# A change to a kernel

A Trainium2 kernel in Tile. Each change is traced through the code before it is run; then its result is given, and at the end why.

## The inputs

From the reference program:

~~~python
D_MODEL = 1024
BATCH = 1
SEQ = 256
DEPTH = 2
MIX_WIDTH = D_MODEL
M_HEADS = 4
M_HEAD_DIM = (MIX_WIDTH // 2) // M_HEADS
M_WIDTH = M_HEADS * M_HEAD_DIM
A_HEADS = 8
A_HEAD_DIM = (MIX_WIDTH - M_WIDTH) // A_HEADS
A_WIDTH = A_HEADS * A_HEAD_DIM
D_FF = 4 * D_MODEL
CONV_WIDTH = 5
M_CHUNK = 64
DILATED_PATTERNS = ((128, 1), (512, 4), (2048, 16))
BAND_BLOCK = 64
ROPE_THETA = 10000.0
NORM_EPS = 1e-6
NEG_INF = -1e30
IN_SPLITS = (M_WIDTH, M_WIDTH, M_WIDTH, M_WIDTH, 2 * M_HEADS, 2 * M_HEADS, A_WIDTH, A_WIDTH, A_WIDTH)
IN_WIDTH = 4 * M_WIDTH + 4 * M_HEADS + 3 * A_WIDTH
N_MIXERS = 2
POOL_WINDOWS = (2, 4, 8, 16)
POOL_GROUPS = len(POOL_WINDOWS)
POOL_GROUP_DIM = D_MODEL // POOL_GROUPS
N_HEADS = 16
N_KV_GROUPS = 4
HEADS_PER_GROUP = N_HEADS // N_KV_GROUPS
HEAD_DIM = D_MODEL // N_HEADS
Q_DIM = N_HEADS * HEAD_DIM
KV_DIM = N_KV_GROUPS * HEAD_DIM
N_BRANCHES = 3
IN_PROJ_DIM = Q_DIM + 2 * N_BRANCHES * KV_DIM + N_BRANCHES * N_HEADS
CMP_STRIDE = 16
def setup_inputs(seed=0):
    out = dict(first_inputs(seed))
    for name, value in second_inputs(seed + 1).items():
        if name != "x":
            out[name + "_2"] = value
    return out
def setup_inputs(seed=0):
    import zlib
    import numpy as np
    out = dict(_drawn_inputs(seed))
    spreads = {}
    factors = {'gate_i_b': 8.0,
     'head_norm_g': 3.848,
     'nsa_pe_k_2': 8.0,
     'nsa_w1_k_2': 3.085,
     'nsa_w2_k_2': 3.171,
     'nsa_pe_v_2': 3.909}
    for name, (base, spread) in spreads.items():
        noise = np.random.default_rng([zlib.crc32(name.encode()), seed]).standard_normal(out[name].shape)
        drawn = base * np.exp(spread * noise) if base else spread * noise
        out[name] = __import__('jax').numpy.asarray(drawn.astype(out[name].dtype))
    for name, factor in factors.items():
        out[name] = (out[name] * factor).astype(out[name].dtype)
    return out
~~~

## The kernel

This version passes the check below. Parts that the changes do not touch are left out, as marked.

~~~python
import math
from contextlib import ExitStack
import numpy as np
import concourse.bass as bass
import concourse.tile as tile
from concourse import mybir
from concourse.bass import ds
F32 = mybir.dt.float32
F32R = mybir.dt.float32r
BF16 = mybir.dt.bfloat16
I32 = mybir.dt.int32
AF = mybir.ActivationFunctionType
# ... lines 13 to 15 left out
KT = D // 128
# ... lines 17 to 41 left out
def _consts():
# ... lines 43 to 64 left out
    for g, w in enumerate(POOL_W):
# ... lines 66 to 101 left out
def wload(K, src, kt, n, cut=1):
# ... lines 103 to 109 left out
    K.line = [last] if K.line else []
    return v
def wsplit(K, v, kt, n, perm=None, cut=1):
# ... lines 113 to 116 left out
    for d, (h, l) in [(v[:, q], (hi[:, q], lo[:, q])) for q in part] if perm is None else [
# ... lines 118 to 120 left out
        with behind(K, list(K.hold) + K.hold_at.pop(K.loads - 1, [])):
            nc.scalar.activation(h, d, AF.Copy)
            K.lo.tensor_tensor(l, d, h.bitcast(F32), op=OP.subtract)
    return hi, lo
def behind(K, hold=None):
# ... lines 126 to 135 left out
class W:
    def __init__(self, K, src, kt, n, perm=None, per=None, cut=1):
# ... lines 138 to 140 left out
        for k0 in range(0, kt, per):
            q = min(per, kt - k0)
            self.parts.append(wsplit(K, wload(K, src[:, k0:k0 + q, :], q, n, cut), q, n, perm, cut))
# ... lines 144 to 146 left out
class Packed:
    def __init__(self, ap, per, k0=0, k1=None, n=slice(None)):
        self.ap, self.per, self.k0, self.n = ap, per, k0, n
    def __getitem__(self, at):
        _, k, n = at
        n = self.n if n == slice(None) else n
        b, o = divmod(self.k0 + k.start, self.per)
        q = k.stop - k.start
        if o + q > self.per:
            return Packed(self.ap, self.per, self.k0 + k.start, None, n)
# ... lines 157 to 160 left out
    nc.tensor.matmul(ps, l[0], r[0], start=start, stop=False)
    nc.tensor.matmul(ps, l[0], r[1], start=False, stop=False)
    nc.tensor.matmul(ps, l[1], r[0], start=False, stop=stop)
def bank(K, tag):
    return K.ps.tile([128, 512], F32, name=tag, tag=tag, bufs=K.banks[tag])
def any_bank(K):
    K.flip = not K.flip
    return bank(K, "mm" if K.flip else "mx")
def evac_hl(K, dst_hi, dst_lo, ps):
    return (K.nc.scalar.activation(dst_hi, ps, AF.Copy),
            K.nc.vector.tensor_tensor(dst_lo, ps, dst_hi.bitcast(F32), op=OP.subtract))
def transpose_hl(K, xT, src, t, nk, k0=0):
    for q in range(0, nk, 4):
        n = min(4, nk - q)
        ps = any_bank(K).rearrange("p (a b) -> p a b", a=4)
        for j in range(n):
            K.nc.tensor.transpose(ps[:, j, :], src[:, (q + j) * 128:(q + j + 1) * 128], K.ident)
        last = evac_hl(K, xT[:, k0 + q:k0 + q + n, 0, t * 128:(t + 1) * 128],
                       xT[:, k0 + q:k0 + q + n, 1, t * 128:(t + 1) * 128], ps[:, :n, :])
# ... lines 180 to 183 left out
def row_bc(K, pool, src, n, name=None, tag=None, tile=None):
# ... lines 185 to 188 left out
def rms_factor(K, x, fill=None):
# ... lines 190 to 195 left out
        K.last = [nc.scalar.activation(junk, x[:, h * 512:(h + 1) * 512], AF.Square, accum_out=ss[:, h:h + 1])]
# ... lines 197 to 205 left out
def layer_norm(K, pool, x, g, b, out, fill=None, done=None, hold=()):
# ... lines 207 to 209 left out
    with K.tc.high_priority():
# ... lines 211 to 219 left out
        for h in range(2):
            o = slice(h * 512, (h + 1) * 512)
            last = nc.vector.scalar_tensor_tensor(out[:, o], out[:, o], mv[:, 3:4], b[:, o], op0=OP.mult, op1=OP.add)
            if done is not None:
                done(h)
    return last
def out_rows(K, wo, yT, k0, nk, x, scale=None, ws=None, tiles=(0, 1)):
    ws = ws or [W(K, wo[:, q:q + 2, :], 2, 1024) for q in range(k0, k0 + nk, 2)]
    for t in tiles:
        for h in range(2):
            ps = bank(K, "mm")
            for n, w in enumerate(ws):
                gemm_tm(K, ps, w, h * 512, 512, yT, t, nk=2, k0=k0 + 2 * n, first=n == 0, last=n == len(ws) - 1)
# ... lines 233 to 252 left out
def gemm_cm(K, ps, w, c0, m, xT, nk=KT):
    for k in range(nk):
        mm3(K.nc, ps, w(k, c0, c0 + m), chan(xT, k), k == 0, k == nk - 1)
def gemm_tm(K, ps, w, c0, n, xT, t, nk=KT, k0=0, first=True, last=True):
    for k in range(nk):
        mm3(K.nc, ps, tok(xT, k0 + k, t), w(k, c0, c0 + n), first and k == 0, last and k == nk - 1)
# ... lines 259 to 261 left out
        K.nc.vector.scalar_tensor_tensor(o, o, scale, acc[t][h], op0=OP.mult, op1=OP.add)
# ... lines 263 to 265 left out
def down_chunk(K, acc, w, hT, nk, first, last, tiles=(0, 1)):
# ... lines 267 to 269 left out
def rope_cm(K, pool, ps, cos, sin, perm, out, name="rp", scale=1.0, tag="mm"):
    nc = K.nc
    n = ps.shape[1]
    if tag is None:
        sw = pool.tile([128, n], F32, name=name + "r", tag=name + "r", bufs=2)
        for q in range(4):
            nc.scalar.activation(sw[32 * q:32 * q + 32], ps[32 * (q ^ 1):32 * (q ^ 1) + 32], AF.Copy, scale=scale)
        nc.vector.scalar_tensor_tensor(out, ps, scale, cos, op0=OP.mult, op1=OP.mult)
# ... lines 278 to 281 left out
    nc.scalar.activation(raw, ps, AF.Copy, scale=scale)
# ... lines 283 to 293 left out
def dilated_half(K, pool, cst, qT, kT, v, yT, hq):
# ... lines 295 to 299 left out
    for hh in range(4):
        h = hq * 4 + hh
        pb = 64 * (h % 2)
        ps = bank(K, "acc")
# ... lines 304 to 316 left out
        else:
            nc.scalar.activation(pT, pt, AF.Copy)
# ... lines 319 to 327 left out
def rows_T(K, yT, src, nk, k0, tiles=(0, 1)):
    ps = bank(K, "mx")[:, :nk * 256].rearrange("p (k i) -> p k i", k=nk)
# ... lines 330 to 333 left out
    evac_hl(K, yT[:, k0:k0 + nk, 0, c], yT[:, k0:k0 + nk, 1, c], ps[:, :, c])
def conv_silu(K, pool, ps, taps, out):
    nc = K.nc
    y = pool.tile([128, 256], F32, name="cy", tag="rpr", bufs=2)
    nc.scalar.activation(out, ps, AF.Copy)
    nc.scalar.activation(y, out, AF.Copy, scale=taps(2))
# ... lines 340 to 347 left out
def gate_rows(K, pool, cst, gT, S):
    nc = K.nc
    ps = bank(K, "acc").rearrange("p (a b) -> p a b", a=2)
# ... lines 351 to 358 left out
    R = lambda q: gm if q == M else (ga if q < 4 else gb)[:36, q % 4, :]
    nc.gpsimd.memset(R(FC), 0.0)
    nc.gpsimd.memset(gm, 0.0)
    nc.vector.tensor_copy(R(LI), ps[:36, 0, :])
    nc.vector.tensor_copy(R(TMP2), ps[:36, 1, :])
    nc.scalar.activation(R(TMP), R(TMP2), AF.Abs)
    nc.scalar.activation(R(TMP), R(TMP), AF.Exp, scale=-1.0)
    nc.scalar.activation(R(TMP), R(TMP), AF.Ln, bias=1.0)
    nc.vector.tensor_scalar(R(LF), R(TMP2), 0.0, None, op0=OP.min)
    nc.vector.tensor_tensor(R(LF), R(LF), R(TMP), op=OP.subtract)
    for d in range(2):
        s = slice(32 * d, 32 * d + 4)
        v = (lambda a: a[s]) if d == 0 else (lambda a: a[s][:, ::-1])
        nc.vector.tensor_tensor_scan(v(R(FC)), v(one), v(R(LF)), 0.0, op0=OP.mult, op1=OP.add)
    nc.vector.tensor_tensor(R(G), R(LI), R(FC), op=OP.subtract)
    for d in range(2):
        s = slice(32 * d, 32 * d + 4)
        v = (lambda a: a[s]) if d == 0 else (lambda a: a[s][:, ::-1])
        nc.vector.tensor_tensor_scan(v(R(M)), v(one), v(R(G)), -BIG, op0=OP.mult, op1=OP.max)
    nc.vector.tensor_tensor(R(TMP), R(FC), R(M), op=OP.add)
    nc.scalar.activation(R(EN), R(TMP), AF.Exp, scale=-1.0)
    nc.vector.tensor_scalar(R(EN), R(EN), math.sqrt(128.0), None, op0=OP.mult)
    nc.vector.tensor_scalar(gm, gm, -1.0, None, op0=OP.mult)
    pt = bank(K, "acc")[:, :144].rearrange("p (q t c) -> p q t c", q=2, t=2)
    for q, src in enumerate((G, EN)):
        for t in range(2):
            nc.tensor.transpose(pt[:, q, t, :], R(src)[:, t * 128:(t + 1) * 128], K.ident[:36, :36])
    col = pool.tile([128, 2, 2, 36], F32, name="gcol", bufs=1)
    nc.vector.tensor_copy(col, pt)
    S.col, S.M = col, R(M)
def mlstm_head(K, pool, cst, qT, kT, v1, gs, S, yT, h):
# ... lines 390 to 415 left out
    for t in range(2):
# ... lines 417 to 429 left out
        nc.scalar.activation(o, po[:, 0, 0:128], AF.Copy, scale=dn[:, 0:1])
# ... lines 431 to 441 left out
def hybrid_layer(K, x, L, A, cst, prm, n2g, gbias, rs, wv, late, pool2, ahead):
    nc = K.nc
    w_in = rows_kt(A["w_in"][L])
    with ExitStack() as es:
# ... lines 446 to 452 left out
        def proj_tm(c, each):
            w = W(K, w_in[:, :, c:c + 512], KT, 512)
            for t in range(2):
                ps = bank(K, "mm")
# ... lines 457 to 459 left out
        for t in range(2):
            rms_scale(K, x[:, t, :], rs[t], g1, xn[:, t, :])
            K.hold = transpose_hl(K, xT, xn[:, t, :], t, KT)
            ps = bank(K, "mm")
            gemm_tm(K, ps, wv, 0, 512, xT, t)
            nc.scalar.activation(v1[:, t, :, 0:128], ps.rearrange("p (h d) -> p h d", h=4), AF.Copy)
# ... lines 466 to 468 left out
        ps = bank(K, "mm")[:16, :256]
        gemm_cm(K, ps, wg, 0, 16, xT)
        gT = pool.tile([16, 256], F32, name="gT")
        nc.scalar.activation(gT, ps, AF.Identity, bias=gbias[:, L:L + 1])
        S = Ctx()
        gate_rows(K, pool, cst, gT, S)
        K.hold = []
# ... lines 476 to 482 left out
        def mlstm_qk(n):
            w = W(K, w_in[:, :, n * 512:(n + 1) * 512], KT, 512) if n else wq
            for b in range(4):
                ps = bank(K, "mm")[:, :256]
# ... lines 487 to 494 left out
        def attn_qk(n, hq):
            c = (2064, 2576)[n] + hq * 256
            w = W(K, w_in[:, :, c:c + 256], KT, 256)
            for b in range(2):
                ps = bank(K, "mm")[:, :256]
                gemm_cm(K, ps, w, b * 128, 128, xT)
                rope_cm(K, pool, ps, cst("cos"), cst("sin"), cst("perm"), qk[n][:, hq * 2 + b, :],
                        scale=-0.125 if n == 0 else 1.0, tag=None if n else "mm")
# ... lines 503 to 509 left out
        proj_tm(3088, lambda t, ps: nc.scalar.activation(av[:, t, :], ps, AF.Copy))
# ... lines 511 to 524 left out
    for q in range(4):
        ps = bank(K, "acc").rearrange("p (k i) -> p k i", k=2)
# ... lines 527 to 530 left out
        for j in range(2):
            k = 2 * q + j
            g = n2g[:, L * 8 + k:L * 8 + k + 1]
            K.hold = [nc.scalar.activation(xT[:, k, 0, :], ps[:, j, :], AF.Copy, scale=g),
# ... lines 535 to 545 left out
        K.hold = K.hold if f == 0 else []
# ... lines 547 to 566 left out
    ahead = ahead(pool)
# ... lines 568 to 573 left out
    return rs, ahead
def pool_ahead(K, A, pool):
    nc = K.nc
    P = Ctx()
# ... lines 578 to 582 left out
    P.w = wsplit(K, raw, KT, 256)
    P.fg = row_bc(K, pool, A["final_g"], D, "fg")
    pc = pool.tile([128, C2.shape[1]], F32, name="poolc")
    nc.sync.dma_start(pc, A["c2"])
    P.amat = pc.rearrange("p (s g t) -> p s g t", s=2, g=4)
    P.g = row_bc(K, pool, A["ln_g_2"][0, 0], D, "lng")
    P.b = row_bc(K, pool, A["ln_b_2"][0, 0], D, "lnb")
    return P
def pool_mix(K, x, rs, P, pool):
    nc = K.nc
    (hi, lo), fg, amat, g, b = P.w, P.fg, P.amat, P.g, P.b
# ... lines 594 to 598 left out
    ps = [any_bank(K).rearrange("p (q t) -> p q t", q=2) for _ in range(4)]
# ... lines 600 to 604 left out
    K.hold = []
# ... lines 606 to 627 left out
        K.lo = nc.gpsimd
        for c, K.hold in zip((0, FF2), hold):
            w.append(W(K, wg[:, :, c:c + 256], KT, 256))
        K.lo = nc.vector
# ... lines 632 to 675 left out
        K.hold = []
# ... lines 677 to 682 left out
def causal_group(K, pool, diag, q, k, v, po, tiles):
# ... lines 684 to 686 left out
    for i in range(4):
        ps = pt = bank(K, "acc")
# ... lines 689 to 700 left out
        else:
            nc.scalar.activation(pT[:, c0:c1], pt[:, c0:c1], AF.Copy)
# ... lines 703 to 707 left out
def gated(K, pool, yg, po, r, first, tiles=(0, 1)):
# ... lines 709 to 711 left out
        K.nc.vector.tensor_tensor(yg, po, bc(r, 64), op=OP.mult)
        return
    tmp = pool.tile([128, 2, 4, 64], F32, name="ntmp", bufs=2)[:, s]
    K.nc.vector.tensor_tensor(tmp, po, bc(r, 64), op=OP.mult)
    K.nc.vector.tensor_tensor(yg, yg, tmp, op=OP.add)
def compressed_pair(K, pool, cst, qT, gp, kcb, vcb, gcol, yg, first):
    nc = K.nc
    ps = bank(K, "acc").rearrange("p (t a i n) -> p t a i n", t=2, a=2, i=4)
# ... lines 720 to 740 left out
    nc.scalar.activation(pcT, pt, AF.Copy)
# ... lines 742 to 748 left out
def nsa_layer(K, x, A, route):
    nc = K.nc
    with ExitStack() as es:
# ... lines 752 to 764 left out
        hold, K.hold = K.hold, []
# ... lines 766 to 768 left out
        def value(n, t):
            ps = bank(K, "mm")[:, :256]
            gemm_tm(K, ps, wkv[n], 256, 256, xT, t)
            nc.scalar.activation(vv[n][:, t].rearrange("p g d -> p (g d)"), ps, AF.Copy)
# ... lines 773 to 779 left out
        def keys(n):
            for b in range(2):
                ps = bank(K, "mm")[:, :256]
                gemm_cm(K, ps, wkv[n], b * 128, 128, xT)
                rope_cm(K, pool, ps, cos, sin, perm, kT[n][:, b, :], tag="mx")
        def gates():
            w = W(K, w_in[:, :, 2560:2608], KT, 48)
            ps = bank(K, "mm")[:48, :256]
# ... lines 788 to 794 left out
        def queries(gp):
            w = W(K, w_in[:, :, gp * 512:(gp + 1) * 512], KT, 512,
                  perm=lambda o: o.rearrange("p (i a d) -> p a i d", a=2, d=64))
            for i in range(4):
                ps = bank(K, "mm")[:, :256]
# ... lines 800 to 802 left out
        def hidden(n):
# ... lines 804 to 808 left out
            for q in range(2):
                ps = bank(K, "mm")[:, :256]
                gemm_cm(K, ps, w, n * 256 + q * 128, 128, xT)
                nc.scalar.activation(rb[:, q, :], ps, AF.Copy)
            blk = pool.tile([128, 16, 4, 15], F32, name="blk", bufs=1)
            for g in range(4):
                pd = bank(K, "mm")[:, :256]
# ... lines 816 to 824 left out
            ph = bank(K, "mm")[:, :60]
# ... lines 826 to 835 left out
        def compressed():
# ... lines 837 to 841 left out
            pk = bank(K, "mm")[:, :60]
# ... lines 843 to 849 left out
            for g in range(4):
                pv = bank(K, "mm")[:15, :64]
# ... lines 852 to 854 left out
        def causal(g, yg, first, tiles=(0, 1), branches=(0, 1)):
# ... lines 856 to 873 left out
        K.hold = []
# ... lines 875 to 896 left out
        S = Route(K, A) if route else None
# ... lines 898 to 904 left out
        self.tile, self.at = tile, 0
# ... lines 906 to 913 left out
class Route:
    def __init__(self, K, A):
        nc = K.nc
        self.K, self.off, n = K, {}, C4.shape[1]
# ... lines 918 to 921 left out
        K.line = [nc.sync.dma_start(self.w, A["router"])]
        self.cst = lambda q: ct[:O4[q][1], O4[q][0]:O4[q][0] + O4[q][2]]
        onsu = K.xp.tile([128, 256], F32R, name="onsu", tag="junk")
        self.on, self.su = onsu[:, :128], onsu[:, 128:]
        nc.scalar.activation(self.on, self.cst("su"), AF.Identity, scale=0.0, bias=1.0)
        nc.scalar.activation(self.su, self.cst("su"), AF.Copy)
# ... lines 928 to 930 left out
    def choose(self, x, t):
        K, nc, sc, w, xT, lg, rk, Q = self.K, self.K.nc, self.sc, self.w, self.xT, self.lg, self.rk, self.Q
        for q in range(2):
# ... lines 934 to 938 left out
            nc.scalar.activation(o, ps, AF.Copy)
        ps = bank(K, "acc")[:, :8]
# ... lines 941 to 959 left out
        K, nc, Q, m = self.K, self.K.nc, self.Q, self.msk
# ... lines 961 to 971 left out
def route_order(K, pool, S):
# ... lines 973 to 1003 left out
    R = wide(pool, 48, 192 + 64, name="R").rearrange("p (a b) -> p a b", a=6)
    for q in range(6):
        nc.vector.tensor_tensor(gt, ge, Q[:, q:q + 1, :].to_broadcast([128, 8, 8]), op=OP.mult)
        nc.vector.tensor_reduce(R[:, q, :], gt, axis=AX.X, op=OP.add)
    ri = pool.tile([1, 17], I32, name="ri")
    nc.vector.tensor_copy(ri[:, 0:16], R[0:1, 0:2, :].rearrange("p a b -> p (a b)"))
    ov = sc(9)[0:1]
    nc.vector.tensor_tensor(ov[:, 0:8], R[0:1, 1, :], cst("lim")[0:1, :], op=OP.is_gt)
    nc.vector.tensor_reduce(ov[:, 8:9], ov[:, 0:8], axis=AX.X, op=OP.max)
    nc.vector.tensor_copy(ri[:, 16:17], ov[:, 8:9])
    cw = pool.tile([128, 8, 2, 2], F32R, name="cw")
    for t in range(2):
        nc.vector.tensor_copy(cw[:, :, t, 0], R[:, 4 + t, :])
        nc.vector.tensor_tensor(cw[:, :, t, 1], R[:, 4 + t, :], cw[:, :, t, 0].bitcast(F32), op=OP.subtract)
    return R, ri, cw
class Tile:
    def __init__(self, s0, kind):
# ... lines 1021 to 1023 left out
        self.xg, self.P, self.sb, self.sg, self.hT = None, None, False, {}, {}
    def take(self, o):
        self.xg, self.PT, self.cs = o.xg, o.PT, o.cs
def buffer(K, pool, name, i, shape, dt, bufs):
    b = K.boxes.get(name)
    return b[i % len(b)] if b else pool.tile(shape, dt, name=name, bufs=bufs)
def select(K, pool, R, p, tl, tiles=(0, 1)):
    nc = K.nc
    if tl.P is None:
        tl.P = pool.tile([128, 2, 128], F32, name="P", bufs=2)
        tl.Pr = pool.tile([128, 2, 128], F32R, name="Pr", bufs=2)
    m = tl.m
    src = K.iota[:, None, :m].to_broadcast([128, 128 // m, m])
    for t in tiles:
        K.last = nc.vector.tensor_scalar(tl.P[:, t, :].rearrange("p (a b) -> p a b", b=m), src, float(tl.s0),
                                R[:, 2 + t, p:p + 1], op0=OP.add, op1=OP.is_equal)
    if 1 in tiles:
        K.last = nc.vector.tensor_copy(tl.Pr, tl.P)
def gather(K, pool, x, R, cw, p, tl, n):
    gather_x(K, pool, x, R, p, tl, n)
    gather_w(K, pool, cw, p, tl, n)
def gather_x(K, pool, x, R, p, tl, n, between=None):
# ... lines 1046 to 1049 left out
    xg = buffer(K, pool, f"xg{n}", 0, *([[128, KT, m], F32] if tl.full else [[128, KT, m // 64, 128], F32R]), dbl)
    if between is None:
        if tl.P is None:
            select(K, pool, R, p, tl)
        steps = [(k, t) for k in range(KT) for t in range(2)]
    else:
        select(K, pool, R, p, tl, [0])
        K.hold_at[K.loads + 2] = [K.last]
        steps = [(k, t) for t in range(2) for k in range(KT)]
    ps = {}
    hold = []
    for k, t in steps:
        if between is not None and (k, t) == (4, 0):
            hold = [between()]
            select(K, pool, R, p, tl, [1])
        if t == 0 and k % 4 == 0:
            ps[k] = bank(K, "mm")[:, :4 * m].rearrange("p (a b) -> p a b", a=4)
        k0 = k - k % 4
        with behind(K, hold):
            nc.tensor.matmul(ps[k0][:, k % 4, :], x[:, t, k * 128:(k + 1) * 128], tl.P[:, t, :m],
# ... lines 1070 to 1073 left out
        if tl.full:
            nc.scalar.activation(xg[:, k0:k0 + 4, :], ps[k0], AF.Copy)
        elif half:
            evac_hl(K, xg[:, k0:k0 + 4, 0, 0:64], xg[:, k0:k0 + 4, 0, 64:128], ps[k0])
        else:
            evac_hl(K, xg[:, k0:k0 + 4, 0, :], xg[:, k0:k0 + 4, 1, :], ps[k0])
    tl.xg = xg
def gather_w(K, pool, cw, p, tl, n):
    nc = K.nc
    dbl = 2 if n == 0 else 1
    Pr = tl.Pr
    pp = bank(K, "mm")
    for t in range(2):
        nc.tensor.matmul(pp[:, t * 128:(t + 1) * 128], Pr[:, t, :], K.identr, start=True, stop=True)
    for t in range(2):
        nc.tensor.matmul(pp[:, 256:258], Pr[:, t, :], cw[:, p, t, :], start=t == 0, stop=t == 1)
    tl.PT = pool.tile([128, 256], F32R, name=f"PT{n}", bufs=dbl)
    K.flip8 = (K.flip8 + 1) % 8
    tl.cs = K.cs[:, K.flip8:K.flip8 + 1]
    nc.scalar.activation(tl.PT, pp[:, 0:256], AF.Copy)
    nc.vector.tensor_reduce(tl.cs, pp[:, 256:258], axis=AX.X, op=OP.add)
# ... lines 1095 to 1103 left out
def fold(K, pool, a, ps, m=64):
    K.nc.scalar.activation(a, ps[64:128, :], AF.Copy)
    K.nc.vector.tensor_tensor(a, ps[0:64, :], a, op=OP.add)
    if m == 32:
        b = pool.tile([32, 512], F32, name="fq")
        K.nc.scalar.activation(b, a[32:64], AF.Copy)
# ... lines 1110 to 1113 left out
        self.p, self.tiles = p, [Tile(*t) for t in tiles]
        self.static = 0 if p == 0 else None
        self.full = self.tiles[0].full
def run_experts(K, pool, A, x, R, ri, cw, y, experts, hook=None, last=False):
    nc = K.nc
    NF = FE // 512
    def begin(E):
# ... lines 1121 to 1126 left out
        E.gu = [Packed(gu[c], 4) for c in range(2 * NF)]
        E.dn = Packed(A["moe_dn"][ds(e, 1)].rearrange("o b p (k n) -> (o b) p k n", k=2), 2)
        for n, tl in enumerate(E.tiles):
            tl.n, tl.g = (f"l{E.p}", "l") if tl.full else (n, n)
        enter(E, 0)
    def enter(E, n):
        if E.tiles[n].xg is None:
            gather(K, pool, x, R, cw, E.p, E.tiles[n], E.tiles[n].n)
    def up1(E, f):
        w = (Raw if E.full else W)(K, E.gu[f], KT, 512)
        for tl in E.tiles:
            ps = bank(K, "mm")
            for k in range(KT):
                if tl.full:
                    G = 128 // tl.m
                    prod_full(K, tl, ps, k % G, tl.xg[:, k], w(k, 0, 512), k < G, k >= KT - G)
                else:
                    prod(K, tl, ps, tl.xg[:, k], w(k, 0, 512), k == 0, k == KT - 1)
# ... lines 1145 to 1147 left out
    def up2(E, f):
        w = (Raw if E.full else W)(K, E.gu[NF + f], KT, 512)
        for tl in E.tiles:
            ps = bank(K, "mm")
            for k in range(KT):
                if tl.full:
                    G = 128 // tl.m
                    prod_full(K, tl, ps, k % G, tl.xg[:, k], w(k, 0, 512), k < G, k >= KT - G)
                else:
                    prod(K, tl, ps, tl.xg[:, k], w(k, 0, 512), k == 0, k == KT - 1)
# ... lines 1158 to 1160 left out
    def mid(E, f):
        for tl in E.tiles:
# ... lines 1163 to 1166 left out
            pt = bank(K, "mm")[:, :4 * m].rearrange("p (a b) -> p a b", a=4)
# ... lines 1168 to 1176 left out
    def down(E, f):
        w = (Raw if E.full else W)(K, E.dn[:, f * 4:f * 4 + 4, :], 4, 1024)
        for tl in E.tiles:
# ... lines 1180 to 1191 left out
            if tl.sb:
                if f == 0:
                    a = buffer(K, pool, "sacc", 0, [128, D], F32, 1)
                    tl.acc = [a[:, 0:512], a[:, 512:1024]]
                for h in range(2):
                    ps = bank(K, "mm")
# ... lines 1198 to 1211 left out
        tl, = E.tiles
# ... lines 1213 to 1217 left out
            combine(tl, [h])
    def weigh(tl, halves=(0, 1)):
        if K.weighed is not None and K.weighed[0] is not tl:
            K.weighed[1]()
        K.weighed = tl, lambda: combine(tl, halves)
        a, b = K.ye
        for h in halves:
            o = slice(h * 512, (h + 1) * 512)
            nc.scalar.activation(a[:, o], tl.acc[h], AF.Copy, scale=tl.cs)
            nc.vector.scalar_tensor_tensor(b[:, o], tl.acc[h], tl.cs, a[:, o].bitcast(F32),
                                           op0=OP.mult, op1=OP.subtract)
        tl.y = a, b
    def combine(tl, halves=(0, 1)):
        if K.weighed is None or K.weighed[0] is not tl:
            return
        K.weighed = None
        a, b = tl.y
        for t in range(2):
            for h in halves:
                o = slice(h * 512, (h + 1) * 512)
                ps = bank(K, "mm")
                nc.tensor.matmul(ps, tl.PT[:, t * 128:(t + 1) * 128], a[:, o], start=True, stop=False)
                nc.tensor.matmul(ps, tl.PT[:, t * 128:(t + 1) * 128], b[:, o], start=False, stop=True)
                nc.vector.tensor_tensor(y[:, t, o], ps, y[:, t, o], op=OP.add)
    def settle():
        if late:
            combine(late.pop(0))
        if late:
            weigh(late[0])
    steps = [(E, f) for E in experts for f in range(NF)]
    late, begun = [], set()
    N = len(steps)
    for i in range(N + 2):
        for E, f in steps[i:i + 3]:
            if id(E) not in begun:
                begun.add(id(E))
                begin(E)
        if i < N:
            E, f = steps[i]
            if f == 0:
                for n in range(1, len(E.tiles)):
                    enter(E, n)
            up1(E, f)
            yield E, f
        if hook is not None:
            hook(i)
        if 1 <= i <= N:
            mid(*steps[i - 1])
        settle()
        if i < N:
            up2(E, f)
            yield E, f
        if i >= 2:
            E, f = steps[i - 2]
            if last and i == N + 1:
                finish(E, f)
                break
            down(E, f)
            if f == NF - 1:
                while late:
                    settle()
                late = list(E.tiles)
                weigh(late[0])
            yield E, f
    while late:
        settle()
def moe_layer(K, x, A, out, ps1, S):
    nc = K.nc
    with ExitStack() as es:
        pool = es.enter_context(K.tc.tile_pool(name="moe", reuse_waits="tile", bufs=1))
        K.cs, K.flip8 = pool.tile([128, 8], F32, name="cs"), 0
        K.identr = pool.tile([128, 128], F32R, name="identr")
        K.iota = pool.tile([128, 128], F32, name="iota")
        F0, F1 = (0, "f"), (128, "f")
        H = lambda s0: (s0, "h")
        NF = FE // 512
        with K.tc.tile_pool(name="exp", reuse_waits="tile", bufs=1) as ep:
            ps1.close()
            K.ps = es.enter_context(K.tc.tile_pool(name="psx", reuse_waits="tile", bufs=1,
                                                   space=bass.MemoryType.PSUM))
# ... lines 1298 to 1304 stand in the diff
            E = [Expert(p, t) for p, t in enumerate(([F0], [F0, H(128)], [F0], [F0], [F0], [(0, "s")], [(0, "q")], [(0, "q")]))]
            gather_x(K, ep, x, S.Q, 0, E[0].tiles[0], 0, lambda: S.place(1))
            K.hold_at[K.loads + 3] = [K.last]
            R, ri, cw = route_order(K, pool, S)
            nc.vector.tensor_copy(K.identr, K.ident)
            gather_w(K, ep, cw, 0, E[0].tiles[0], 0)
            y = K.xTp.tile([128, 2, D], F32, name="y", tag="xT0")
            ye = K.xTp.tile([128, 2, D], F32R, name="ye", tag="xT1")
            K.ye, K.weighed = (ye[:, 0], ye[:, 1]), None
            for t in range(2):
# ... lines 1315 to 1330 stand in the diff
                    p, n = ahead[i - 3]
# ... lines 1332 to 1341 stand in the diff
                    done += 1
            for _ in light:
                pass
            over = nc.values_load(ri[0:1, 16:17], min_val=0, max_val=1)
            with K.tc.If(over > 0):
                K.line = []
                rest = ((0, F1), (1, H(192)), (2, F1), (3, H(128)), (5, H(64)), (6, H(32)), (7, H(32)))
                for _ in go([Expert(p, [t]) for p, t in rest]):
                    pass
        with K.tc.tile_pool(name="fin", reuse_waits="tile", bufs=1) as fp:
            g = row_bc(K, fp, A["ln_g_2"][1, 1], D, "lng")
            b = row_bc(K, fp, A["ln_b_2"][1, 1], D, "lnb")
            o = fp.tile([128, 2, D], F32, name="o")
            hold = []
            for t in range(2):
                def store(h):
                    c = slice(h * 512, (h + 1) * 512)
                    nc.sync.dma_start(out[0, t * 128:(t + 1) * 128, c], o[:, t, c])
                hold = [layer_norm(K, fp, y[:, t, :], g, b, o[:, t, :], None, store, hold)]
def build(tc, A, out, stage=None):
    nc = tc.nc
    K = Ctx()
    K.lo = nc.vector
    K.tc, K.nc, K.hold, K.hold_at, K.spare, K.loads, K.line, K.boxes = tc, nc, [], {}, {}, 0, [], {}
    with ExitStack() as es:
        K.cons = es.enter_context(tc.tile_pool(name="cons", reuse_waits="tile", bufs=1))
        K.xp = es.enter_context(tc.tile_pool(name="xp", reuse_waits="tile", bufs=1))
        K.raw = es.enter_context(tc.tile_pool(name="raw", reuse_waits="tile", bufs=5))
        K.hl = es.enter_context(tc.tile_pool(name="hl", reuse_waits="tile", bufs=4))
        dense = es.enter_context(ExitStack())
        K.xTp = dense.enter_context(tc.tile_pool(name="xT", reuse_waits="tile", bufs=1))
        K.banks, K.flip = {"mm": 2, "mx": 2, "acc": 4}, False
        K.ident = K.cons.tile([128, 128], F32, name="ident")
        nc.scalar.dma_start(K.ident, A["ident"])
        half = K.cons.tile([128, 4], F32, name="mhalf")
        K.mhalf = half[:, 0:1]
        nc.vector.memset(K.mhalf, -0.5)
        nc.scalar.activation(half[:, 1:2], K.mhalf, AF.Square)
        ps1 = es.enter_context(ExitStack())
        K.ps = ps1.enter_context(tc.tile_pool(name="ps", reuse_waits="tile", bufs=4, space=bass.MemoryType.PSUM))
        x = K.xp.tile([128, 2, D], F32, name="x", tag="x")
        for t in range(2):
            with tc.high_priority():
                nc.sync.dma_start(x[:, t, :], A["x"][0, t * 128:(t + 1) * 128, :])
        if stage in (None, "hyb", "pool"):
            rs = [rms_factor(K, x[:, t, :]) for t in range(2)]
        with ExitStack() as ms:
            mlp = lambda: ms.enter_context(tc.tile_pool(name="mlp", reuse_waits="tile", bufs=1))
            if stage in (None, "hyb"):
                cp = ms.enter_context(tc.tile_pool(name="c1", reuse_waits="tile", bufs=1))
                ct = cp.tile([128, C1.shape[1]], F32, name="c1")
                cst = lambda n: (sel if n in O0 else ct)[:(O0 | O1)[n][1], (O0 | O1)[n][0]:(O0 | O1)[n][0] + (O0 | O1)[n][2]]
                prm = K.cons.tile([128, 80], F32, name="prm")
                sel = K.cons.tile([128, 72], F32, name="sel")
                n2g = K.cons.tile([128, 16], F32, name="n2g")
                gb = half[:16, 2:4]
                def consts():
                    nc.sync.dma_start(gb, A["gate_b"])
                    nc.sync.dma_start(prm, A["conv"])
                    nc.sync.dma_start(sel, A["c0"])
                    nc.sync.dma_start(ct, A["c1"])
                    nc.sync.dma_start(n2g, A["n2g"])
                    nc.vector.tensor_scalar(prm, prm, 0.5, None, op0=OP.mult)
                with ExitStack() as m0:
                    rs, wv = hybrid_layer(K, x, 0, A, cst, prm, n2g, gb, rs, None, consts,
                                          lambda: m0.enter_context(tc.tile_pool(name="mlp0", reuse_waits="tile", bufs=1)),
                                          lambda pool: first_weights(K, A, 1) if stage is None else None)
                if stage is None:
                    pools = []
                    mlp1 = lambda: pools.append(mlp()) or pools[0]
                    rs, ahead = hybrid_layer(K, x, 1, A, cst, prm, n2g, gb, rs, wv, lambda: None, mlp1,
                                             lambda pool: pool_ahead(K, A, pool))
                    scaled = pool_mix(K, x, rs, ahead, pools[0])
            elif stage == "pool":
                pool = mlp()
                scaled = pool_mix(K, x, rs, pool_ahead(K, A, pool), pool)
        if stage in (None, "pool"):
            ffn_layer(K, x, A, scaled)
        S = None
        if stage in (None, "nsa"):
            x, S = nsa_layer(K, x, A, stage is None)
        if stage in (None, "moe"):
            if S is None:
                S = Route(K, A)
# ... lines 1426 to 1448 left out
def kernel(**inputs):
# ... lines 1450 to 1453 left out
    for name, a in arrays_of(inputs).items():
# ... lines 1455 to 1461 left out
~~~

## The check

Each version is built for the chip and then run in the instruction-level simulator with its race detector on. The run must end, and the outputs must be finite and agree with the reference within bounds. A version can fail by a data race, a semaphore race, a deadlock, NaN or inf, wrong values, a read of memory that it has not written, or a refusal by the build. The simulator fills memory that was never written with NaN and refuses most reads of bytes that still belong to an earlier tile. Tile gives a tile its slot at its first write; tiles of one tag take their slots in the order in which the code first writes them, while other ready work may be reordered; a deadlock over slots is found when the kernel is built. The race detector takes semaphore waits and drains, with what follows from them, as order. Queue order serves between TensorE's matmuls and transposes, except in the row-tile case below; on another engine it does not order a compute instruction's write after an earlier compute instruction's read, whatever the distance. It also counts as data races, when nothing orders them, two engines on one PSUM bank and 32-partition quadrant, reads included; two matmuls from different row tiles of one tiling mode into one bank and quadrant; and two Pool instructions in which different Q7 cores both read or both write the same 16 partitions, the cores being counted from each operand's start partition. A wait on an engine's compute instruction covers its earlier compute instructions. Most reads of SBUF or PSUM bytes last written under another tensor's name are refused, padding included.

## Change 1, to the kernel above

~~~diff
--- before.py
+++ after.py
@@ -1298,7 +1298,7 @@
             K.banks = {"mm": 4, "acc": 4}
             spare = [("xg0", 2), ("more", 1), ("box0", 1), ("box1", 1), ("box2", 1)]
             for q in range(44):
-                for n in range(q > 0, 5 if q < 2 else 2):
+                for n in range(q > 0, (5, 4)[q] if q < 2 else 2):
                     K.spare[K.loads + 7 + 9 * q + n] = lambda n=n: ep.tile(
                         [128, 2048], F32, name=f"spare{n}", tag=spare[n][0], bufs=spare[n][1])
             nc.vector.tensor_copy(K.iota, S.cst("iota"))
@@ -1315,16 +1315,35 @@
                 nc.vector.tensor_scalar(y[:, t, :], x[:, t, :], ALPHA, None, op0=OP.mult)
             go = lambda *a: run_experts(K, ep, A, x, R, ri, cw, y, *a)
             E[1].tiles[1].sb = True
-            ahead = [(1, 0), (1, 1), (5, 0), (6, 0), (7, 0)]
+            ahead = [(1, 0), (1, 1)]
+            slots = {6: 0, 7: 32, 5: 64}
+            def few():
+                b = ep.tile([128, 2048], F32, name="box2", tag="box2")
+                xg = b[:, 0:1024].rearrange("p (k m) -> p k m", m=128)
+                K.boxes["sgl"] = [b[:, c:c + 512] for c in (1024, 1536)]
+                P = b[:, 1536:1792].rearrange("p (t m) -> p t m", t=2)
+                for p, c in slots.items():
+                    tl = E[p].tiles[0]
+                    select(K, ep, R, p, tl)
+                    for t in range(2):
+                        nc.vector.tensor_copy(P[:, t, c:c + tl.m], tl.P[:, t, :tl.m])
+                    gather_w(K, ep, cw, p, tl, f"l{p}")
+                    tl.xg = xg[:, :, c:c + tl.m]
+                for k0 in range(0, KT, 4):
+                    ps = bank(K, "mm").rearrange("p (a b) -> p a b", a=4)
+                    for k in range(k0, k0 + 4):
+                        for t in range(2):
+                            nc.tensor.matmul(ps[:, k % 4, :], x[:, t, k * 128:(k + 1) * 128], P[:, t, :],
+                                             start=t == 0, stop=t == 1)
+                    nc.scalar.activation(xg[:, k0:k0 + 4, :], ps, AF.Copy)
             def boxes():
-                b = [ep.tile([128, 2048], t, name=f"box{n}", tag=f"box{n}") for n, t in enumerate((F32R, F32, F32))]
-                g = [b[1][:, c:c + 512] for c in range(0, 2048, 512)]
+                b = [ep.tile([128, 2048], t, name=f"box{n}", tag=f"box{n}") for n, t in enumerate((F32R, F32))]
                 K.boxes["xg1"] = [b[0][:, 0:1024].rearrange("p (k o m) -> p k o m", o=1, m=128)]
                 K.boxes["hT1"] = [b[0][:, c:c + 512].rearrange("p (k o m) -> p k o m", o=1, m=128) for c in (1024, 1536)]
-                K.boxes["sg1"], K.boxes["sgl"], K.boxes["sacc"] = g[0:2], g[2:4], [b[2][:, 0:1024]]
-                for p, c, m in ((5, 1024, 64), (6, 1536, 32), (7, 1792, 32)):
-                    K.boxes[f"xgl{p}"] = [b[2][:, c:c + KT * m].rearrange("p (k m) -> p k m", m=m)]
+                K.boxes["sg1"], K.boxes["sacc"] = [b[1][:, c:c + 512] for c in (0, 512)], [b[1][:, 1024:2048]]
             def hook(i):
+                if i == 3:
+                    few()
                 if i == 4:
                     boxes()
                 if 3 <= i < len(ahead) + 3:
@@ -1332,10 +1351,10 @@
                     select(K, ep, R, p, E[p].tiles[n])
                 if 4 <= i < len(ahead) + 4:
                     p, n = ahead[i - 4]
-                    gather(K, ep, x, R, cw, p, E[p].tiles[n], f"l{p}" if p > 1 else n)
-            light, done, due = go([E[5], E[6], E[7]]), 0, 0.0
-            rate = (0.4, 1.35, 0.45, 0.45, 0.45)
-            for q, (e, f) in enumerate(go([E[q] for q in (0, 1, 2, 3, 4)], hook, True)):
+                    gather(K, ep, x, R, cw, p, E[p].tiles[n], n)
+            light, done, due = go([E[6], E[7], E[5]]), 0, 0.0
+            rate = (0.4, 1.4, 0.48, 0.48, 0.48)
+            for e, f in go([E[q] for q in (0, 1, 2, 3, 4)], hook, True):
                 if E[5].tiles[0].xg is not None:
                     due += rate[e.p]
                 while done < int(due) and next(light, None):
~~~

### Trace

**1. Hunks in the diff's order.**
- Spare loop: for q=1 the range of n drops from 1..4 to 1..3, so tag `box2` is lent to a weight load once instead of twice.
- `ahead` shrinks to (1,0),(1,1). `few()` is new. It takes a `box2` tile [128,2048] F32 and places in it `xg` (columns 0:1024), `sgl` (1024:1536 and 1536:2048) and `P` (1536:1792).
- `boxes()` takes only `box0` and `box1`. `sacc` moves to `box1` 1024:2048, and the `xgl{p}` boxes go.
- `hook`: `few()` runs at i == 3, and `gather` always gets `n`.
- The light order becomes E6, E7, E5. The rates change, and the loop variable q goes.

**2. Spare tags against the new moment of `few()`.** Could a load take `box2` after `few()` has it, and wait for a release that comes much later? Take two loads per up and two per down, since `Packed(..., 4)` covers KT=8 in two parts and the down weights use 2 of 4. With offsets from the `K.loads` at the loop, i=0 makes loads 0–3, i=1 makes 4–7, i=2 makes 8–13, and i=3 up1 makes 14–15. `hook(3)` follows, then up2 makes 16–17 and down 18–19. The q=0 keys are 7..11, so `box2` is lent at 11, which is in i=2 and before `few()`. The q=1 keys are now 17, 18, 19 (`more`, `box0`, `box1`). The old key 20 would have been `box2` in i=4, after `few()`, and that is exactly the one removed. `box0` and `box1` at 18 and 19 come before `boxes()` at `hook(4)`. The body of `wload` is left out, but an offset of one changes none of these orders. From q=2 on only `more` is lent.

**3. Light loads shifting the count.** `few()` sets `E[5].tiles[0].xg` at i=3. The yields after up2 and down of i=3 and up1 of i=4 then bring `due` to 0.4, 0.8 and 1.2. The first light step therefore comes after loads 20–21, past every box key. Later keys name `more` only, a one-slot tag whose holders finish in code order.

**4. `P` and the second `sgl` slot share bytes.** `P` is columns 1536:1792 and `sgl[1]` is 1536:2048. Is `P` still needed when `sgl[1]` is written? The only reads of `P` are the 16 matmuls in `few()`, all in code before any light `up1`. Both are slices of the one tile `b`, so the write after read is tracked, and the later write carries no second tensor name.

**5. Coverage of `P` and `xg`.** The slots are 6 → 0:32, 7 → 32:64 and 5 → 64:128, given kinds q, q and s with m = 32, 32 and 64. Those widths agree with the removed table `((5, 1024, 64), (6, 1536, 32), (7, 1792, 32))`. For each t the columns 0..127 are all written by `tensor_copy(P[:, t, c:c + tl.m], ...)`. The evacuation for k0 = 0 and 4 writes all of `xg`. No NaN byte is read here.

**6. The matmuls.** `x[:, t, k*128:(k+1)*128]` and `P[:, t, :]` are both F32 in SBUF, and the output is [128,128] in one bank. Four groups share that bank. Does a `start` clear another group's bits while it still accumulates? The t loop is innermost, so group k ends before k+1 starts. The Trainium skill's PSUM page says a `first_mm` clears bits and not data, so finished groups survive. The ScalarE copy reads PSUM after all four groups and writes F32 to SBUF, which is legal.

**7. Consumers of `tl.xg`.** `tl.xg = xg[:, :, c:c + tl.m]`, and `prod_full` gets `tl.xg[:, k]`, which is [128,m] with unit step and F32, the same shape as the old boxed form. The body of `prod_full` is left out; its arguments keep shape and dtype. `enter` tests `xg is None`, so no gather into a removed `xgl` box happens.

**8. The P and Pr tiles, `bufs=2`.** First writes run in the order E0, E6, E7, E5, (1,0), (1,1). Does E5's need a slot that is never freed? E6's `Pr` ends with its `gather_w`, and its `P` ends with two copies, both before E5's `select` in code. (1,0) is selected at i=3 after E5's uses. (1,1) is selected at i=4, and (1,0) is gathered right after. No cycle over slots.

**9. `mm` banks in `few()`.** Three `pp` banks and two `ps` banks rotate over four slots. Each is evacuated by `activation` and `tensor_reduce` before its slot is needed again in code order.

**10. `K.cs` columns.** `flip8` gives E0 1, E6 2, E7 3, E5 4, (1,0) 5, (1,1) 6, E2 7, E3 0, E4 1. Only E0's column is reused, after E0 is done. E5, last in the light stream, keeps column 4.

**11. `boxes()` users.** `xg1`, `hT1`, `sg1` and `sacc` are set at i=4, and (1,1) is gathered at i=5. `sacc` is 1024 wide, as `a[:, 512:1024]` needs, and disjoint from `sg1` at 0:1024. `sgl` is set at i=3 and the light stream starts at i=4. Nothing in the loop printed still uses q.

**12. Light order.** Does E6 first, with m=32, leave rows that E5 would read unwritten? `mid` sizes its bank by `4 * m`, and `fold` writes `a` from 64 rows of `ps` before reading it. The inner lines of `mid` and up1 are left out, so this closes only on what is printed. `weigh` flushes another tile's pending `combine` through `K.weighed[1]()`, so the changed interleaving cannot lose a `ye`.

**13. Accumulators.** An earlier light start puts E6's accumulators beside E0's. Lines 1180–1191 are left out. The old stream started inside E0 only if E0 is at least eight steps long, so that overlap may be new.

**14. Weighing.** No step found a fault. The riskiest new access is `sgl[1]` over `P`, closed by both being slices of the single tile `b`, with every read of `P` earlier in code. Next is the `box2` slot order, closed by `(5, 4)[q]`. The forecast is that the version passes; the remaining doubt lies in the lines left out.

Verdict before the run: it passes the check (chance of passing: 82 in 100).

### Result

The version passed the check. It also gave the right result on a Trainium2 chip.

## Why change 1 passed

A near version deadlocked:

~~~text
DeadlockException: Deadlock detected!
Tile spare4_10107 (needed by I-10108, InstDMACopy from kernel.py::109) is waiting for a slot of tag 'box2' of pool 'exp' (bufs=1); all of that tag's slots are held by box2_10027.
Tile P_12172 (needed by I-12174, InstTensorScalarPtr from kernel.py::1038) is waiting for a slot of tag 'P' (without tag= or offset=, a tile's tag is its name) of pool 'exp' (bufs=2); all of that tag's slots are held by P_10244, P_10392.
If the tiles on a line above must be live at the same time, raise bufs= for their tag or give some of them another tag.
  line 1477, in kernel: with tile.TileContext(nc, schedule_with_timeline_sim=True) as tc:
~~~

From that version to this one:

~~~diff
--- before.py
+++ after.py
@@ -1343,5 +1343,5 @@
                 K.boxes["sg1"], K.boxes["sacc"] = [b[1][:, c:c + 512] for c in (0, 512)], [b[1][:, 1024:2048]]
             def hook(i):
-                if i == 2:
+                if i == 3:
                     few()
                 if i == 4:
~~~

The easiest place to break was tag `box2`, which has one slot. `few()` takes it, and the light stream reads its `xg` and `sgl` parts to the end. A weight load that asks for `box2` after `few()` cannot get a slot, while the light steps stand behind that load: here `K.line` and `issue_after` queue their weight loads behind it.

The spare table lends `box2` at offset 7 + 9·0 + 4 = 11. At two loads per weight, i = 2 makes loads 8–9 before `hook(2)` and 10–13 after it. With `if i == 3: few()`, load 11 comes first and releases the slot. The `(5, 4)[q]` bound removes the other request, offset 20, which falls in up1 of i = 4, after `few()`.

The near version differs only in `if i == 2: few()`, so load 11 came after it. Its message says this: `spare4_10107` waits for `box2`, held by `box2_10027`. The `P_12172` line is likely a consequence: its holders, P_10244 and P_10392, have higher ids than the blocked load. What a build with `few()` at 3 and offset 20 kept would do was not run.

The rule, a tag's slots being taken in the code's order of first writes, comes from the check's text and the message.

The trace in hindsight. The forecast was right. Step 2 decided it: load 11 falls in i = 2, before `few()`, and key 20 is the one removed; the near version's message names that same tag. Its two loads per weight rest on the left-out `W` and `wload` lines, and the message agrees with the placing of load 11 after `hook(2)`.

Step 10 is false at "Only E0's column is reused": the seven experts of `rest` in the `If` block would take columns 2, 3, 4, 5, 6, 7 and 0 again, harmlessly, as both streams are drained by then.

Steps 7, 12 and 13 rest on left-out lines, step 13 also on E0's length. The result settles their doubts for this version, and the chip run agrees.

To carry over. When a long-lived tile takes a one-slot tag that is also lent to weight loads, list each load number that asks for the tag and place it before or after the hook that takes the tile, within the loop trip as well as by trip.
